# Two-depth hybrid attention network with mixture-of-experts over 256 tokens

A Trainium2 kernel in Tile, and a series of changes to it. Each change is traced through the code, then its result is given.

The kernel keeps 256 tokens of width 1024 in SBUF and runs `layer1` twice, then, for each depth, `layer2` and `moe`, each in a `phase` with its own SBUF and PSUM pools. Weight pieces arrive by DMA through a ring, are split on ScalarE and VectorE into `hi` and `lo` parts, and are multiplied in three TensorE products per step by `mm3`. In `layer2` several attention branches write head pairs into `og`, `finish` normalises them, and the `out` projection adds the residual through `c["alpha_i"]`. `_t` and `bank` pick a tag from the size and from `self.sub`, falling back to the plain tag where `TWO`, `ONE` or `MOE` has no suffixed key. Tile derives the waits from accesses to tiles, and a tile's slot returns after its last access.

## The inputs

The reference program's inputs, by name, type and shape:

~~~text
x: float32 [1, 256, 1024]
norm_g: float32 [2, 1024]
w_in: float32 [2, 1024, 8524]
gate_b: float32 [2, 3, 1024]
conv_w: float32 [2, 4, 1536]
a_log: float32 [2, 4]
dt_bias: float32 [2, 4]
dn_onorm: float32 [2, 128]
pool_w: float32 [2, 4, 128, 128]
pool_scale: float32 [2, 512]
q_norm: float32 [2, 128]
k_norm: float32 [2, 128]
w_branch: float32 [2, 3, 512, 1024]
w_out: float32 [2, 1024, 1024]
w_in_2: float32 [2, 1024, 4260]
b_forget_2: float32 [2, 4]
g_cq_2: float32 [2, 256]
g_ckv_2: float32 [2, 128]
w_uq_2: float32 [2, 256, 384]
w_ukv_2: float32 [2, 128, 512]
g_head_2: float32 [2, 16, 64]
w_out_2: float32 [2, 1024, 1024]
ln1_g_2: float32 [2, 1024]
ln1_b_2: float32 [2, 1024]
w_group_2: float32 [2, 1024, 4]
b_group_2: float32 [2, 4]
w_expert_2: float32 [2, 1024, 16]
b_expert_2: float32 [2, 16]
w1_2: float32 [2, 16, 1024, 512]
w3_2: float32 [2, 16, 1024, 512]
w2_2: float32 [2, 16, 512, 1024]
ln2_g_2: float32 [2, 1024]
ln2_b_2: float32 [2, 1024]
~~~

## The kernel

This version passes the check below. Parts that the changes do not touch are left out, as marked.

~~~python
import math
from contextlib import ExitStack, contextmanager
import numpy as np
import concourse.bass as bass
import concourse.tile as tile
from concourse import mybir
F32 = mybir.dt.float32
F32R = mybir.dt.float32r
BF16 = mybir.dt.bfloat16
I32 = mybir.dt.int32
AF = mybir.ActivationFunctionType
OP = mybir.AluOpType
AX = mybir.AxisListType
PSUM = bass.MemoryType.PSUM
T = 256
D = 1024
DEPTH = 2
NEG = -1.0e30
MARK = -3.0e38
SLOTS = 64
NE = 16
ALPHA = (2.0 * DEPTH) ** 0.25
THETA = 10000.0
TOPK = 64
MAGIC = 1597463007.0
RING = 6
ONE = dict(w4=14, w4s=2, w2=4, w2n=16, w2s=1, w1=14, w1s=3, hi=3, lo=3, pd=4, p=2, pn=2)
TWO = dict(w4=13, w4a=7, w2=4, w2a=10, w1=2, w1a=6, hi=3, lo=3, pd=3, p=2, pa=3)
MOE = dict(w4=14, w2=8, w1=8, w=8, p=8)
def _rope(half):
    j = np.arange(half, dtype=np.float32)
    inv = (np.float32(THETA) ** (-(j / np.float32(half)))).astype(np.float32)
    ang = np.arange(T, dtype=np.float32)[:, None] * inv[None, :]
    c, s = np.cos(ang), np.sin(ang)
    lay = lambda a: a.reshape(2, 128, 2 * half).transpose(1, 0, 2).reshape(128, 4 * half)
    return lay(np.concatenate([c, c], 1)), lay(np.concatenate([-s, s], 1))
def _consts():
    import ml_dtypes
    i = np.arange(128)
    f = {}
    f["ident"] = np.eye(128)
    f["ones"] = np.ones((128, 128))
    f["triu"] = (i[:, None] <= i[None, :]) * 1.0
    f["striu"] = (i[:, None] < i[None, :]) * 1.0
    f["stril"] = (i[:, None] > i[None, :]) * 1.0
    f["ntril"] = (i[:, None] >= i[None, :]) * -1.0
    f["nones"] = -np.ones((128, 128))
    f["bdones"] = (i[:, None] // 64 == i[None, :] // 64) * 1.0
    f["alpha_i"] = np.eye(128) * ALPHA
    f["ca"], f["sa"] = _rope(64)
    f["ci"], f["si"] = _rope(32)
    f["cm"], f["sm"] = _rope(16)
    f["slot"] = np.broadcast_to(np.arange(64.0), (128, 64))
    f["rev16"] = np.broadcast_to(16.0 - np.arange(16.0), (128, 16))
    f["rev4"] = np.broadcast_to(4.0 - np.arange(4.0), (128, 4))
    b = {}
    b["m1"] = ((i[:, None] // 2 == i[None, :] // 2) & (i[:, None] % 2 == 1) & (i[None, :] % 2 == 0)) * 1.0
    for s in (1, 2, 4, 8, 16, 32, 64):
        b["mt%d" % s] = ((i[:, None] // (2 * s) == i[None, :] // (2 * s)) & (i[:, None] // s % 2 == 0)
                         & (i[None, :] // s % 2 == 1)) * 1.0
    b["identb"] = np.eye(128)
    b["causal"] = np.where(i[None, :] <= i[:, None], 0.0, NEG)
    b["causal01"] = (i[None, :] <= i[:, None]) * 1.0
    b["sb_t"] = np.where(i[:, None] < i[None, :], 0.0, NEG)
    q = np.arange(T)[:, None]
# ... lines 66 to 89 left out
_FO, _FC, _BO, _BC, _BANDA, _BANDB = _consts()
_PV = {}
_W1 = {}
_W2 = {}
def _lay_t(w):
    k, n = w.shape
    return list(w.reshape(k // 128, 128, n // 128, 128).transpose(2, 1, 0, 3).reshape(n // 128, 128, k))
def _lay_n(w, kk):
    k, n = w.shape
    c = w.reshape(k // 128, 128, n).transpose(1, 0, 2)
    return [c[:, i:i + kk].reshape(128, -1) for i in range(0, k // 128, kk)]
def _pieces(groups, index):
    out = []
    for name, ps in groups:
        index[name] = (len(out), [p.shape[1] for p in ps])
        for p in ps:
            if p.shape[1] < 1024:
                p = np.concatenate([p, np.zeros((128, 1024 - p.shape[1]), p.dtype)], 1)
            out.append(p)
    return np.stack(out)
def _first_pieces(start, n):
    widths = {i0 + j: w for i0, ws in _W1.values() for j, w in enumerate(ws)}
    return [(i, widths[i]) for i in range(start, start + n)]
def arrays(inputs):
    cols = []
    def add(name, a):
        a = np.asarray(a).reshape(-1, 128)
        _PV[name] = (sum(c.shape[0] for c in cols), a.shape[0])
        cols.append(a)
# ... lines 119 to 132 left out
    for l in range(DEPTH):
# ... lines 134 to 156 left out
        g.append(("out", _lay_n(wo[:, 0:512], 2) + _lay_n(wo[:, 512:1024], 2)))
        p2.append(_pieces(g, _W2))
    a = {"c_f": _FC, "c_b": _BC, "band_a": _BANDA, "band_b": _BANDB, "pv": pv, "rv": rv, "wr": wr,
         "p1": np.stack(p1), "p2": np.stack(p2)}
    for n in ("x", "pool_w", "w_uq_2", "w_ukv_2", "w1_2", "w3_2", "w2_2"):
        a[n] = np.ascontiguousarray(inputs[n])
    return a
class K:
    def __init__(self, tc, ctx, I, out, stop=None):
        self.tc, self.nc, self.I, self.out, self.stop = tc, tc.nc, I, out, stop
        nc = tc.nc
        pool = lambda name, bufs, **k: ctx.enter_context(tc.tile_pool(name=name, bufs=bufs, **k))
        self.cp = pool("const", 1)
        self.xp = pool("xp", 1)
        self.sm = pool("small", 2)
        self.ring = pool("ring", RING)
        ld = nc.sync.dma_start
        const = lambda name, n, dt=F32: self.cp.tile([128, n], dt, name=name)
        self.x = self.xp.tile([128, 2, D], F32, name="x")
# ... lines 176 to 178 left out
        self.wr = self.cp.tile([128, DEPTH, 8, 20], F32, name="wr")
        self.early, self.loads, self.bufs = [], 0, ONE
        early = lambda n: self.early.extend(
            self.load(I["p1"][0, i, :, :w], w) for i, w in _first_pieces(len(self.early), n))
# ... lines 183 to 192 left out
            nc.gpsimd.dma_start(self.wr[:, l], I["wr"][l])
        self.c = {k: fc[:, o:o + n] for k, (o, n) in _FO.items()}
        self.b = {k: bc[:, o:o + n] for k, (o, n) in _BO.items()}
        self.pv = {k: pv[:, o:o + n] for k, (o, n) in _PV.items()}
        self.rv = []
        for l in range(DEPTH):
            o = l * (nr // DEPTH)
            cut = lambda a, b: rv[:, o + a:o + b]
            self.rv.append(dict(a_log=cut(0, 4), dt_bias=cut(4, 8), b_forget=cut(8, 12), b_route=cut(12, 32),
                                q_norm=cut(32, 160), k_norm=cut(160, 288)))
    @contextmanager
    def phase(self, name, bufs):
        with self.tc.tile_pool(name=name, bufs=1) as self.wp, \
                self.tc.tile_pool(name=name + "p", bufs=1, space=PSUM) as self.pp:
            self.bufs, self.sub, self.loads = bufs, "", 0
            yield
    def _t(self, tag, n, name, shape, dt):
        tag = tag + self.sub if tag + self.sub in self.bufs else tag
        t = self.wp.tile([128, n], dt, name=name, tag=tag, bufs=self.bufs[tag])
        if len(shape) < 2:
            return t
        t = t[:, :math.prod(shape)]
        letters = "abcd"[:len(shape)]
        return t.rearrange("p (%s) -> p %s" % (" ".join(letters), " ".join(letters)),
                           **dict(zip(letters[:-1], shape[:-1])))
    def w4(self, name, *shape, dt=F32):
        return self._t("w4", 1024, name, shape, dt)
    def w2(self, name, *shape, dt=F32):
        return self._t("w2", 512, name, shape, dt)
    def w1(self, name, *shape, dt=F32):
        return self._t("w1", 256, name, shape, dt)
    def big(self, name, n, dt=F32):
        ts = [self.w4(name, 4, T, dt=dt) for _ in range((n + 3) // 4)]
        return [ts[i // 4][:, i % 4] for i in range(n)]
    def s(self, name, *shape, bufs=2, dt=F32):
        return self.sm.tile([128] + list(shape), dt, name=name, bufs=bufs)
    def junk(self, n):
        return self.sm.tile([128, 256], BF16, name="junk", tag="junk" + self.sub, bufs=2)[:, :n]
    def bank(self, tag=None):
        if tag is None:
            tag = "p" + self.sub if "p" + self.sub in self.bufs else "p"
        return self.pp.tile([128, 512], F32, name=tag, tag=tag, bufs=self.bufs[tag])
    def dbank(self):
        return self.bank("pd")
    def bank4(self):
        return self.bank().rearrange("p (h n) -> p h n", h=4)
    def mm(self, out, lhsT, rhs, start, stop):
        self.nc.tensor.matmul(out, lhsT, rhs, start=start, stop=stop, skip_group_check=True)
    def mm3(self, out, lhsT, rhs, start, stop):
        self.mm(out, lhsT[0], rhs[0], start, False)
        self.mm(out, lhsT[0], rhs[1], False, False)
        self.mm(out, lhsT[1], rhs[0], False, stop)
    def tr(self, out, in_):
        n = in_.shape[0]
        self.nc.tensor.transpose(out, in_, self.c["ident"][:n, :n])
    def load(self, src, n=1024):
        more = self.bufs.get("w", 0)
        if self.loads % (RING + more) < RING:
            t = self.ring.tile([128, 1024], F32, name="w", tag="w")
        else:
            t = self.wp.tile([128, 1024], F32, name="w", tag="w", bufs=more)
        self.loads += 1
        self.nc.sync.dma_start(t[:, :n], src)
        return t[:, :n]
    def split(self, a, hi, lo):
        self.nc.scalar.copy(hi, a)
        self.nc.vector.tensor_tensor(lo, a, hi.bitcast(F32), op=OP.subtract)
    def piece(self, src, n):
        w = self.early.pop(0) if self.early else self.load(src, n)
        hi = self.wp.tile([128, 1024], F32R, name="hi", tag="hi", bufs=self.bufs["hi"])[:, :n]
        lo = self.wp.tile([128, 1024], F32R, name="lo", tag="lo", bufs=self.bufs["hi"])[:, :n]
        self.split(w, hi, lo)
        return hi, lo
    def group(self, blk, l, name):
        i0, ns = (_W1 if blk == 1 else _W2)[name]
        for j, n in enumerate(ns):
            yield self.piece(self.I["p%d" % blk][l, i0 + j, :, :n], n)
# ... lines 270 to 285 left out
    def proj_n(self, blk, l, name, act, n, use, extra=None):
        kk = len(act[0])
        k, g, ps = 0, 0, None
        for hi, lo in self.group(blk, l, name):
            c = hi.shape[1] // n
            v = [a.rearrange("p (k n) -> p k n", k=c) for a in (hi, lo)]
            for j in range(c):
                if k == 0:
# ... lines 294 to 297 left out
                for tb in range(2):
                    ts = slice(tb * 128, tb * 128 + 128)
                    self.mm3(ps[tb], (act[0][k][:, ts], act[1][k][:, ts]), (v[0][:, j], v[1][:, j]),
                             k == 0 and not extra, k == kk - 1)
                k += 1
                if k == kk:
# ... lines 304 to 306 left out
    def rsqrt(self, dst, a):
        V = self.nc.vector
        sh = list(a.shape)
        t = self.sm.tile(sh, F32, name="rsq_t", tag="rsq_t" + self.sub)
        h = self.sm.tile(sh, F32, name="rsq_h", tag="rsq_h" + self.sub)
        V.tensor_scalar(dst.bitcast(I32), a.bitcast(I32), -0.5, MAGIC, op0=OP.mult, op1=OP.add)
        V.tensor_scalar(h, a, -0.5, None, op0=OP.mult)
        for _ in range(3):
            V.tensor_tensor(t, dst, dst, op=OP.mult)
            V.tensor_tensor(t, t, h, op=OP.mult)
            V.scalar_tensor_tensor(dst, t, 1.5, dst, op0=OP.add, op1=OP.mult)
    def rstd(self, dst, a, scale, eps):
        self.nc.vector.tensor_scalar(a, a, scale, eps, op0=OP.mult, op1=OP.add)
        self.rsqrt(dst, a)
    def softplus(self, dst, src, shape):
        nc = self.nc
        t = self.s("sp", *shape)
        nc.scalar.activation(t, src, AF.Abs)
        nc.scalar.activation(t, t, AF.Exp, scale=-1.0)
        nc.scalar.activation(t, t, AF.Ln, bias=1.0)
        nc.vector.scalar_tensor_tensor(dst, src, 0.0, t, op0=OP.max, op1=OP.add)
    def affine(self, i, dst, ps, scale, bias):
        nc = self.nc
        if i % 2:
            if scale is None:
                nc.vector.tensor_copy(dst, ps)
            elif bias is None:
                nc.vector.tensor_scalar(dst, ps, scale, None, op0=OP.mult)
            else:
                nc.vector.tensor_scalar(dst, ps, scale, bias, op0=OP.mult, op1=OP.add)
        elif scale is None:
            nc.scalar.copy(dst, ps)
        elif bias is None:
            nc.scalar.activation(dst, ps, AF.Copy, scale=scale)
        else:
            nc.scalar.activation(dst, ps, AF.Identity, scale=scale, bias=bias)
    def transposed(self, src, name, scale=None, bias=None, keep=True):
        full = self.big(name, 8) if keep else None
        hi, lo = self.big(name + "h", 8, F32R), self.big(name + "l", 8, F32R)
        for c in range(8):
            ps = self.bank()[:, :T]
            for tb in range(2):
                self.tr(ps[:, tb * 128:(tb + 1) * 128], src[tb][:, c * 128:(c + 1) * 128])
            col = lambda a: None if a is None else a[:, c:c + 1]
            f = full[c] if keep else self.w1("trf")
            self.affine(c, f, ps, col(scale), col(bias))
            self.split(f, hi[c], lo[c])
        return full, (hi, lo)
    def rope(self, dst, src, cos, sin, half):
        V = self.nc.vector
        n = src.shape[1]
        bc = lambda a: a[:, None, :].to_broadcast([128, n, a.shape[1]])
        t = self.w2("ropet")[:, :n * 2 * half].rearrange("p (n d) -> p n d", n=n)
        V.tensor_tensor(t[:, :, :half], src[:, :, half:], bc(sin[:, :half]), op=OP.mult)
        V.tensor_tensor(t[:, :, half:], src[:, :, :half], bc(sin[:, half:]), op=OP.mult)
        V.tensor_tensor(dst, src, bc(cos), op=OP.mult)
        return t
    def softmax(self, ps, scale, dst):
        V = self.nc.vector
        mx = self.s("mx", 6, bufs=6)
        n = len(ps)
        for i, p in enumerate(ps):
# ... lines 369 to 377 left out
        for i, p in enumerate(ps):
            w = p.shape[1]
            self.nc.scalar.activation(dst[:, o:o + w], p, AF.Exp, bias=mx[:, 2:3], scale=scale,
                                      accum_out=mx[:, 3 + i:4 + i])
            o += w
        if n == 2:
            V.tensor_tensor(mx[:, 3:4], mx[:, 3:4], mx[:, 4:5], op=OP.add)
        V.reciprocal(mx[:, 5:6], mx[:, 3:4])
        V.tensor_scalar(dst, dst, mx[:, 5:6], None, op0=OP.mult)
    def layer1(self, l):
        nc, I, c, b = self.nc, self.I, self.c, self.b
        V, A = nc.vector, nc.scalar
        x = self.x
        pv = {k[:-1]: v for k, v in self.pv.items() if k.endswith(str(l)) and not k[:-1].endswith("_2")}
        rv = self.rv[l]
        bank, bank4, w1, w2, w4, s = self.bank, self.bank4, self.w1, self.w2, self.w4, self.s
        tok = lambda i: slice(i * 128, (i + 1) * 128)
        t4 = lambda name: w2(name, 4, 128)
        tab = {}
        for n in ("q", "k"):
            g = rv[n + "_norm"]
            tab[n] = (w1("tc" + n, 2, 128), w1("ts" + n, 2, 128))
            for j, tn in enumerate(("ca", "sa")):
                src = c[tn].rearrange("p (b n) -> p b n", b=2)
# ... lines 402 to 407 left out
        for tb in range(2):
            A.activation(h[tb], x[:, tb], AF.Square, accum_out=ss[:, tb:tb + 1])
        self.rstd(r, ss, 1.0 / D, 1e-6)
        for tb in range(2):
# ... lines 412 to 434 left out
        def conv(g, i, ps):
            y = z[g][:, i]
            tap = lambda j: cw[:, j * 12 + g * 4 + i:j * 12 + g * 4 + i + 1]
            A.activation(y, ps, AF.Copy, scale=tap(3))
            for j in (2, 1, 0):
                d = 3 - j
                V.scalar_tensor_tensor(y[:, d:], ps[:, :T - d], tap(j), y[:, d:], op0=OP.mult, op1=OP.add)
        def silu2(dst, src, t):
            A.activation(t, src, AF.Tanh, scale=0.5)
            V.scalar_tensor_tensor(dst, t, 1.0, src, op0=OP.add, op1=OP.mult)
# ... lines 445 to 493 left out
        LT, AT, TT, TN = [], [], [], []
        for ch in range(2):
# ... lines 496 to 508 left out
            L = t4("L")
# ... lines 510 to 603 left out
            def use(g, tb, ps):
                p4 = ps.rearrange("p (h n) -> p h n", h=4)
                for h in range(4):
                    A.activation(self.junk(128), p4[:, h], AF.Square, accum_out=s2[:, tb, h:h + 1])
                self.rstd(rr[n][:, tb], s2[:, tb], 1.0 / 128, 1e-6)
                d = t4("roped")
                t = self.rope(d, p4, tab[n][0][:, tb], tab[n][1][:, tb], 64)
                V.tensor_tensor(d, d, t, op=OP.add)
                if n == "k":
                    V.tensor_tensor(d, d, rr[n][:, tb, :, None].to_broadcast([128, 4, 128]), op=OP.mult)
                else:
                    V.tensor_scalar(rr[n][:, tb], rr[n][:, tb], 128.0 ** -0.5, None, op0=OP.mult)
                p2 = bank4()
                for h in range(4):
                    self.tr(p2[:, h], d[:, h])
                A.copy(sT[n][:, :, tok(tb)], p2)
# ... lines 620 to 623 left out
        for qb in range(2):
            S = 128 * (qb + 1)
# ... lines 626 to 668 left out
        def gates(n):
            gt[n] = self.big("gt", 8)
            pt("g%d" % n, lambda j, ps: A.activation(gt[n][j], ps, AF.Tanh, scale=0.5,
                                                     bias=hgb[:, n * 8 + j:n * 8 + j + 1]))
        def branch(n, br, last):
            act = ([br[0][:, j] for j in range(4)], [br[1][:, j] for j in range(4)])
            def use(i, ps):
                if n == 1:
                    V.scalar_tensor_tensor(mg[i], gt[n][i], 1.0, ps, op0=OP.add, op1=OP.mult)
                    return
                t = w1("mt")
                V.scalar_tensor_tensor(t, gt[n][i], 1.0, ps, op0=OP.add, op1=OP.mult)
                V.tensor_tensor(mg[i], mg[i], t, op=OP.add)
                if last:
                    self.split(mg[i], mgs[0][i], mgs[1][i])
            self.proj_t(1, l, "b%d" % n, act, use, per=2)
# ... lines 685 to 690 left out
        for qb in range(2):
# ... lines 692 to 696 left out
            mk = self.sm.tile([128, T], BF16, name=f"mk{qb}")
# ... lines 698 to 703 left out
        for h in range(4):
            pT = w2("pT")
            pst = bank()
            for qb in range(2):
                S = 128 * (qb + 1)
# ... lines 709 to 738 left out
        def use(hf, tb, ps):
            cs = slice(hf * 512, (hf + 1) * 512)
            V.scalar_tensor_tensor(x[:, tb, cs], ps, 0.5, x[:, tb, cs], op0=OP.mult, op1=OP.add)
        self.proj_n(1, l, "out", mgs, 512, use)
    def layer2(self, l, xT, xs):
        nc, I, c, b = self.nc, self.I, self.c, self.b
        V, A = nc.vector, nc.scalar
# ... lines 746 to 754 left out
        def pv_pair(g, parts):
            ps = bank()
            for j, lst in enumerate(parts):
                for i, (v, p, q0) in enumerate(lst):
                    self.mm(ps[j * 64:j * 64 + 64, q0:T], v, p, i == 0, i == len(lst) - 1)
            A.copy(og[g // 4][:, g % 4], ps[:, :T])
        def finish(o, g0):
            sq = w4("hsq", 4, T)
            V.tensor_tensor(sq, o, o, op=OP.mult)
            for i in (0, 2):
                ps = bank()
                p2 = ps.rearrange("p (h n) -> p h n", h=2)
                self.mm(p2, c["bdones"], sq[:, i:i + 2], True, True)
                V.tensor_scalar(sq[:, i:i + 2], p2, 1.0 / 64, 1e-6, op0=OP.mult, op1=OP.add)
            A.activation(sq, sq, AF.Ln)
            A.activation(sq, sq, AF.Exp, scale=-0.5)
            for i in range(4):
                V.scalar_tensor_tensor(o[:, i], o[:, i], gh[:, g0 + i:g0 + i + 1], sq[:, i], op0=OP.mult, op1=OP.mult)
            hi, lo = w4("ogh", 4, T, dt=F32R), w4("ogl", 4, T, dt=F32R)
            self.split(o, hi, lo)
            return hi, lo
        def heads(scale, logits, nbr=1):
            pts = []
            for j in range(2):
                pt_ = (w4("pt2")[:, :768], w2("pt1")[:, :384]) if nbr == 3 else (w2("pt")[:, :384],)
                at = lambda br: pt_[br // 2][:, (br % 2) * 384:(br % 2) * 384 + 384]
                for qb in range(2):
                    S = 128 * (qb + 1)
                    p = (w4 if nbr == 3 else w1)("p")[:, :nbr * S]
                    parts, o = [], 0
                    for n in ((2, 1) if nbr == 3 else (1,)):
                        ps = bank()[:, :n * S]
                        for i in range(n):
                            logits(j, qb, ps[:, i * S:i * S + S], o + i)
                        parts.append(ps)
                        o += n
                    self.softmax(parts, scale, p)
                    for br in range(nbr):
                        pst = bank()
                        for i in range(qb + 1):
                            self.tr(pst[:, tok(i)], p[:, br * S + i * 128:br * S + i * 128 + 128])
                        if qb:
                            A.copy(at(br)[:, 128:384], pst[:, 0:256])
                        else:
                            A.copy(at(br)[:, 0:128], pst[:, 0:128])
                pts.append([at(br) for br in range(nbr)])
            return pts
        def weigh(g, pts, values):
            parts = []
            for j in range(2):
                lst = []
                for br, p in enumerate(pts[j]):
                    lst.append((values(j, 0, br), p[:, 0:256], 0))
                    lst.append((values(j, 1, br), p[:, 256:384], 128))
                parts.append(lst)
            pv_pair(g, parts)
        def attend(g, scale, logits, values):
            weigh(g, heads(scale, logits), values)
        sbqk = w4("sbqk", 4, T)
        pt("sbqk", lambda i, ps: A.activation(sbqk[:, i], ps, AF.Copy, scale=0.125) if i < 2
           else V.tensor_copy(sbqk[:, i], ps))
        vv = w4("vv", 2, 512)
        pn("vv", 512, lambda g, tb, ps: A.copy(vv[:, tb], ps))
        self.sub = "a"
        for hp in range(2):
            parts = []
            for h in (2 * hp, 2 * hp + 1):
                q, k = sbqk[half(h), hp], sbqk[half(h), 2 + hp]
                ps = bank()
                self.mm(ps[:, 0:256], k[:, tok(0)], q, True, False)
                self.mm(ps[:, 256:384], k[:, tok(1)], q[:, tok(1)], False, False)
                z = ps[:, 0:384]
                a, e = w2("sba")[:, :384], w2("sbe")[:, :384]
                A.activation(a, z, AF.Abs)
                A.activation(a, a, AF.Exp, scale=-1.0)
                A.activation(a, a, AF.Ln, bias=1.0)
                V.scalar_tensor_tensor(a, z, 0.0, a, op0=OP.max, op1=OP.add)
                for o in (0, 256):
                    V.tensor_tensor(a[:, o:o + 128], a[:, o:o + 128], c["striu"], op=OP.mult)
                self.mm(ps[:, 0:256], c["ntril"], a[:, 0:256], False, False)
                self.mm(ps[:, 128:256], c["nones"], a[:, 256:384], False, False)
                self.mm(ps[:, 256:384], c["ntril"], a[:, 256:384], False, False)
                for o in (0, 256):
                    self.mm(ps[:, o:o + 128], b["identb"], b["sb_t"], False, o == 256)
                A.activation(e, z, AF.Exp)
                hc = slice(h * 64, h * 64 + 64)
                parts.append([(vv[:, 0, hc], e[:, 0:256], 0), (vv[:, 1, hc], e[:, 256:384], 128)])
            pv_pair(hp, parts)
        self.sub = ""
        lat = w4("lat", 2, 384)
        s2, rr, lf = s("ls2", 2, 2), s("lrr", 2, 2), s("lf", 2, 4)
        kr = s("kr", 2, 32)
        latT = w4("latT", 3, T)
        def use_mla(g, tb, ps):
            A.copy(lat[:, tb], ps[:, 0:384])
            V.tensor_tensor(lf[:, tb], ps[:, 416:420], rv["b_forget"], op=OP.add)
            t = self.rope(kr[:, tb:tb + 1], ps[:, None, 384:416], c["cm"][:, tb * 32:tb * 32 + 32],
                          c["sm"][:, tb * 32:tb * 32 + 32], 16)
            V.tensor_tensor(kr[:, tb:tb + 1], kr[:, tb:tb + 1], t, op=OP.add)
            A.activation(self.junk(256), lat[:, tb, 0:256], AF.Square, accum_out=s2[:, 0, tb:tb + 1])
            A.activation(self.junk(128), lat[:, tb, 256:384], AF.Square, accum_out=s2[:, 1, tb:tb + 1])
            p2 = bank()
            for i in range(3):
                self.tr(p2[:, tok(i)], lat[:, tb, tok(i)])
            for i in range(3):
                g_ = pv["g_cq"][:, i:i + 1] if i < 2 else pv["g_ckv"]
                A.activation(latT[:, i, tok(tb)], p2[:, tok(i)], AF.Copy, scale=g_)
        pn("mla", 420, use_mla)
        V.tensor_scalar(s2[:, 0], s2[:, 0], 0.5, None, op0=OP.mult)
        self.rstd(rr, s2, 1.0 / 128, 1e-6)
        fqk = w4("fqk", 4, T)
        pt("fqk", lambda i, ps: A.activation(fqk[:, i], ps, AF.Copy, scale=0.125) if i < 2
           else V.tensor_copy(fqk[:, i], ps))
        self.sub = "a"
        t = s("lst", 2, 4)
        V.tensor_scalar(lf, lf, -1.0, None, op0=OP.mult)
        self.softplus(t, lf, [2, 4])
        V.tensor_scalar(lf, t, -1.0, None, op0=OP.mult)
        for hp in range(2):
            uf = []
            for j in range(2):
                h = 2 * hp + j
                u = w1("uf")
                for ch in range(2):
                    V.tensor_scalar(u[:, tok(ch)], c["triu"], lf[:, ch, h:h + 1], None, op0=OP.mult)
                uf.append(u)
            def logits(j, qb, ps, br):
                h = 2 * hp + j
                self.mm(ps, fqk[half(h), hp, tok(qb)], fqk[half(h), 2 + hp, :128 * (qb + 1)], True, False)
                if qb:
                    self.mm(ps[:, 0:128], lf[:, 0, h:h + 1].to_broadcast([128, 128]), c["stril"], False, False)
                    self.mm(ps[:, 0:128], uf[j][:, tok(1)], c["ones"], False, False)
                self.mm(ps[:, tok(qb)], uf[j][:, tok(qb)], c["stril"], False, False)
                self.mm(ps[:, tok(qb)], b["identb"], b["causal"], False, True)
# ... lines 889 to 891 left out
        wkv = self.load(I["w_ukv_2"][l], 512)
        mq, mk, mv = w4("mq", 4, T), w4("mk", 4, T), w2("mv", 2, 256)
        for tb in range(2):
            ps = bank()
            for k in range(2):
                self.mm(ps[:, :384], latT[:, k, tok(tb)], wuq[:, k], k == 0, k == 1)
            q = w2("mqn")[:, :384].rearrange("p (h n) -> p h n", h=4)
            A.activation(q, ps[:, :384].rearrange("p (h n) -> p h n", h=4), AF.Copy, scale=rr[:, 0, tb:tb + 1])
            cm, sm = c["cm"][:, tb * 32:tb * 32 + 32], c["sm"][:, tb * 32:tb * 32 + 32]
            d = s("mqr", 4, 32)
            t = self.rope(d, q[:, :, 64:96], cm, sm, 16)
            V.tensor_tensor(q[:, :, 64:96], d, t, op=OP.add)
            ps = bank()
            self.mm(ps, latT[:, 2, tok(tb)], wkv, True, True)
            p4 = ps.rearrange("p (h n) -> p h n", h=4)
            kf = w2("mkn")[:, :384].rearrange("p (h n) -> p h n", h=4)
            A.activation(kf[:, :, 0:64], p4[:, :, 0:64], AF.Copy, scale=rr[:, 1, tb:tb + 1])
            V.tensor_scalar(mv[:, tb].rearrange("p (h n) -> p h n", h=4), p4[:, :, 64:128], rr[:, 1, tb:tb + 1],
                            None, op0=OP.mult)
            V.tensor_copy(kf[:, :, 64:96], kr[:, tb:tb + 1].to_broadcast([128, 4, 32]))
            for src, dst in ((q, mq), (kf, mk)):
                p2 = bank4()
                for h in range(4):
                    self.tr(p2[0:96, h], src[:, h])
                A.copy(dst[0:96, :, tok(tb)], p2[0:96])
        for hp in range(2):
            def logits(j, qb, ps, br):
                h = 2 * hp + j
                self.mm(ps, mq[0:96, h, tok(qb)], mk[0:96, h, :128 * (qb + 1)], True, False)
                self.mm(ps[:, tok(qb)], b["identb"], b["causal"], False, True)
            attend(4 + hp, 96.0 ** -0.5, logits, lambda j, i, br: mv[:, i, (2 * hp + j) * 64:(2 * hp + j) * 64 + 64])
        self.sub = ""
        dT = [w4("dqT", 4, T), w4("dqkT", 4, T), w4("dkT", 4, T)]
        dv = [w4("dv"), w4("dv")]
        def use_d(i):
            def f(g, tb, ps):
                if i < 3:
                    d = w2("droped", 8, 64)
                    t = self.rope(d, ps.rearrange("p (h n) -> p h n", h=8), c["ci"][:, tb * 64:tb * 64 + 64],
                                  c["si"][:, tb * 64:tb * 64 + 64], 32)
                    V.tensor_tensor(d, d, t, op=OP.add)
                    p2 = bank4()
                    for j in range(4):
                        self.tr(p2[:, j], d[:, 2 * j:2 * j + 2].rearrange("p a n -> p (a n)"))
                    A.copy(dT[i][:, :, tok(tb)], p2)
                else:
                    o = (i - 3) * 512
                    A.copy(dv[tb][:, o:o + ps.shape[1]], ps)
            return f
        rot = lambda m: dT[m // 4][:, m % 4]
        for i in range(3):
            pn("d%d" % i, 512, use_d(i))
        pts = []
        self.sub = "a"
        for hp in range(2):
            def logits(j, qb, ps, br):
                m = br * 2 + hp
                self.mm(ps, rot(m)[half(j), tok(qb)], rot(6 + m)[half(j), :128 * (qb + 1)], br in (0, 2), False)
                dm = b["dil%d" % br]
                self.mm(ps, b["identb"], dm[:, 128:384] if qb else dm[:, 0:128], False, br > 0)
            pts.append(heads(0.125, logits, 3))
        self.sub = ""
        for i in (3, 4):
            pn("d%d" % i, 512 if i < 4 else 256, use_d(i))
        self.sub = "a"
        for hp in range(2):
            def values(j, i, br):
                o = br * 256 + (2 * hp + j) * 64
                return dv[i][:, o:o + 64]
            weigh(6 + hp, pts[hp], values)
        f2 = finish(og[1], 4)
        self.sub = ""
        act = ([f[0][:, j] for f in (f1, f2) for j in range(4)], [f[1][:, j] for f in (f1, f2) for j in range(4)])
        def use(hf, tb, ps):
            A.copy(self.x[:, tb, hf * 512:(hf + 1) * 512], ps)
        def extra(hf, tb, ps):
            for k in range(4):
                self.mm(ps[:, tok(k)], xT[hf * 4 + k][:, tok(tb)], c["alpha_i"], k == 0, False)
        self.proj_n(2, l, "out", act, 512, use, extra)
        self.norm([self.x[:, 0], self.x[:, 1]])
    def norm(self, z):
        V = self.nc.vector
        st, mv, r, nm = self.s("bst", 2, 2, 6), self.s("bmv", 2, 2), self.s("brs", 2), self.s("bnm", 1)
        for tb in range(2):
            for i in range(2):
                V.bn_stats(st[:, tb, i], z[tb][:, i * 512:(i + 1) * 512])
            V.bn_aggr(mv[:, tb], st[:, tb])
        self.rstd(r, mv[:, :, 1], 1.0, 1e-5)
        V.scalar_tensor_tensor(nm, mv[:, 1, 0:1], -1.0, r[:, 1:2], op0=OP.mult, op1=OP.mult)
        self.nc.scalar.activation(z[1], z[1], AF.Identity, scale=r[:, 1:2], bias=nm)
        V.tensor_scalar(z[0], z[0], mv[:, 0, 0:1], r[:, 0:1], op0=OP.subtract, op1=OP.mult)
    def first_of(self, eq, rev, n, name):
        V = self.nc.vector
        V.tensor_tensor(eq, eq, rev[:, None, :].to_broadcast([128, 2, n]), op=OP.mult)
        m = self.s(name, 2, bufs=1)
        V.tensor_reduce(m, eq, axis=AX.X, op=OP.max)
        V.tensor_tensor(eq, eq, m[:, :, None].to_broadcast([128, 2, n]), op=OP.is_equal)
    def moe(self, l, zh, x1):
        tc, nc, I, c, b = self.tc, self.nc, self.I, self.c, self.b
        V, A_ = nc.vector, nc.scalar
        pv = {k[:-3]: v for k, v in self.pv.items() if k.endswith("_2" + str(l))}
        rv = self.rv[l]
        bank, w1, w2, w4 = self.bank, self.w1, self.w2, self.w4
        tok = lambda i: slice(i * 128, (i + 1) * 128)
        sm = lambda name, *sh: self.s("e" + name, *sh, bufs=1)
        zs = []
        for tb in range(2):
# ... lines 999 to 1034 left out
        A = sm("A", 2, 16)
# ... lines 1036 to 1134 left out
    def load_w(self, src, k):
        t = self.load(src.rearrange("(k p) n -> p k n", p=128) if k > 1 else src)
        return t.rearrange("p (k n) -> p k n", k=k)
    def overflow(self, l, cnt, G2, x1, ov):
        tc, nc, I = self.tc, self.nc, self.I
        V = nc.vector
        mx = self.sm.tile([128, 1], F32, name="mxc", bufs=1)
        mi = self.sm.tile([128, 1], I32, name="mxi", bufs=1)
# ... lines 1143 to 1147 left out
        g = self.sm.tile([128, 2, 1], F32, name="ovg", bufs=1)
        ht, y = self.w2("oht", 2, T), self.w2("oy")
        acc = [[self.bank() for _ in range(2)] for _ in range(2)]
        ps = self.bank().rearrange("p (a n) -> p a n", a=2)
        with tc.If(n > SLOTS):
            with tc.For_i(0, NE, 1) as e:
                V.tensor_copy(g, G2[:, :, bass.ds(e, 1)])
                for f in range(4):
# ... lines 1156 to 1175 left out
    def run(self):
        nc, tc = self.nc, self.tc
        out = self.out.rearrange("(b p) d -> p b d", p=128)
        fin = lambda y: [nc.sync.dma_start(out[:, i], y[i]) for i in range(2)]
        x = self.x
        with self.phase("one", ONE):
            for l in range(DEPTH):
                self.layer1(l)
                if self.stop == ("a", l):
                    return fin([x[:, 0], x[:, 1]])
        tok = [x[:, 0], x[:, 1]]
        aff = (None, None)
        for l in range(DEPTH):
            pv = {k[:-3]: v for k, v in self.pv.items() if k.endswith("_2" + str(l))}
            with self.phase(f"two{l}", TWO):
                xT, xs = self.transposed(tok, "xT", *aff)
                self.layer2(l, xT, xs)
            with self.phase(f"moe{l}", MOE):
                x1 = self.chan(tok, "x1", pv["ln1_g"], pv["ln1_b"])
                if self.stop == ("m", l):
                    return self.untranspose(x1, fin)
                self.moe(l, tok, x1)
                aff = (pv["ln2_g"], pv["ln2_b"])
                self.norm(tok)
                if self.stop == ("b", l) or l + 1 == DEPTH:
                    return self.untranspose(self.chan(tok, "xT", *aff), fin)
    def chan(self, src, name, scale, bias):
        full = self.big(name, 8)
        for c in range(8):
            ps = self.bank()[:, :T]
            for tb in range(2):
                self.tr(ps[:, tb * 128:(tb + 1) * 128], src[tb][:, c * 128:(c + 1) * 128])
            self.affine(c, full[c], ps, scale[:, c:c + 1], bias[:, c:c + 1])
        return full
    def untranspose(self, xT, fin):
        y = [self.w4("y0"), self.w4("y1")]
        for tb in range(2):
            for hf in range(2):
                ps = self.bank()
                for k in range(4):
                    self.tr(ps[:, k * 128:(k + 1) * 128], xT[hf * 4 + k][:, tb * 128:(tb + 1) * 128])
                (self.nc.scalar.copy if hf else self.nc.vector.tensor_copy)(y[tb][:, hf * 512:(hf + 1) * 512], ps)
        fin(y)
def kernel(**inputs):
    import concourse.bacc as _bacc
    from concourse.bass_utils import run_bass_kernel_spmd as _run
    nc = _bacc.Bacc("TRN2", target_bir_lowering=False, num_devices=1)
    host = arrays({k: np.asarray(v) for k, v in inputs.items()})
    aps = {}
    for name, a in host.items():
        aps[name] = nc.dram_tensor("in_" + name, a.shape, mybir.dt.from_np(a.dtype), kind="ExternalInput").ap()
    out = nc.dram_tensor("out_0", (1, T, D), F32, kind="ExternalOutput").ap()
    with tile.TileContext(nc) as tc, ExitStack() as ctx:
        K(tc, ctx, aps, out[0]).run()
    r = _run(nc, [{"in_" + k: v for k, v in host.items()}], core_ids=[0])
    return r.results[0]["out_0"]
~~~

## The check

Each version is built for the chip and then run in the instruction-level simulator with its race detector on. The run must end, and the outputs must be finite and agree with the reference within bounds. A version can fail by a data race (a PSUM bank conflict among them), a semaphore race, a deadlock, NaN or inf, wrong values, a read of memory that it has not written, or a refusal by the build. The simulator fills memory that was never written with NaN and refuses most reads of bytes that still belong to an earlier tile. Tile gives a tile its slot at its first write; tiles of one tag take their slots in the order in which the code first writes them, while other ready work may be reordered; a deadlock over slots is found when the kernel is built.

## Change 1, to the kernel above

~~~diff
--- before.py
+++ after.py
@@ -23,10 +23,11 @@
 THETA = 10000.0
 TOPK = 64
 MAGIC = 1597463007.0
-RING = 6
+RING = 5
+OUT_ORDER = (0, 1, 4, 5, 2, 3, 6, 7)
 ONE = dict(w4=14, w4s=2, w2=4, w2n=16, w2s=1, w1=14, w1s=3, hi=3, lo=3, pd=4, p=2, pn=2)
-TWO = dict(w4=13, w4a=7, w2=4, w2a=10, w1=2, w1a=6, hi=3, lo=3, pd=3, p=2, pa=3)
-MOE = dict(w4=14, w2=8, w1=8, w=8, p=8)
+TWO = dict(w4=11, w4b=5, w2=4, w2a=5, w2b=5, w1=2, w1a=6, w1b=4, w1o=16, hi=3, lo=3, pd=2, p=1, pa=2, pb=3)
+MOE = dict(w4=11, w2=6, w1=6, w=19, p=8)
 def _rope(half):
     j = np.arange(half, dtype=np.float32)
     inv = (np.float32(THETA) ** (-(j / np.float32(half)))).astype(np.float32)
@@ -50,6 +51,7 @@
     f["ca"], f["sa"] = _rope(64)
     f["ci"], f["si"] = _rope(32)
     f["cm"], f["sm"] = _rope(16)
+    f["eps"] = np.full((128, 1), 1e-6)
     f["slot"] = np.broadcast_to(np.arange(64.0), (128, 64))
     f["rev16"] = np.broadcast_to(16.0 - np.arange(16.0), (128, 16))
     f["rev4"] = np.broadcast_to(4.0 - np.arange(4.0), (128, 4))
~~~

The change shortens `RING` to 5, rewrites the slot counts in `TWO` and `MOE`, which drops `w4a` and adds several tags, and adds an `eps` constant and an `OUT_ORDER` tuple. Two things are to be checked: whether the 11 `w4` slots hold every `w4` tile alive at once in `layer2`, and whether `pd=2`, `p=1` and `pa=2` cover the PSUM banks held together there.

`self.sub` takes the values `""` and `"a"` in `layer2`, and the new `TWO` has no `w4a`, so `_t` puts every `w4` tile on the 11 plain slots. Alive when `use_d(2)` copies into `dT[2]`: `xT` 2, `xs` 4, `og[1]` 1, `dqT` and `dqkT` 2, and the `f1` pair 2, which no line from `wkv =` on assigns and `act` still reads. That is 11; `dkT` is the twelfth.

None of the 11 can leave. The three-branch `logits` reads `rot(m)` and `rot(6 + m)`, so no pass over `dqT` and `dqkT` ends without `dkT`. `og[1]`, `f1` and `xT` are read after that loop. `xs` is read until the `d4` projection, but `use_d(3)` copies into `dv`, also `w4` and behind `dkT`, so its two `pd` banks stay full and `d4` gets none.

For PSUM, `proj_n` fills `ps[0]` and `ps[1]`, two banks, and `parts` holds two under `pa=2`. With `p=1`, the bank `p2` of tb 0 waits for its copy into `dkT`, so the transposes of tb 1 wait behind it. The circle is closed and the kernel cannot be scheduled.

Verdict: it deadlocks.

Result: the version deadlocked.

~~~text
DeadlockException: Deadlock detected!
Tile p_8830 (needed by I-8831, InstMatmult from kernel.py::249) is waiting for a slot of tag 'p' (without tag= or offset=, a tile's tag is its name) of pool 'two0p' (bufs=1); all of that tag's slots are held by p_8818.
Tile dkT_8539 (needed by I-8823, InstTensorCopy from kernel.py::938) is waiting for a slot of tag 'w4' of pool 'two0' (bufs=11); all of that tag's slots are held by dqT_8537, dqkT_8538, og_7627, ogh_8344, ogl_8345, xT_7572, xT_7573, xTh_7574, xTh_7575, xTl_7576, xTl_7577.
Tile pd_9162 (needed by I-9164, InstMatmult from kernel.py::242) is waiting for a slot of tag 'pd' (without tag= or offset=, a tile's tag is its name) of pool 'two0p' (bufs=2); all of that tag's slots are held by pd_9086, pd_9087.
[cut]
~~~

## Change 2, to the kernel above

~~~diff
--- before.py
+++ after.py
@@ -942,7 +942,6 @@
         for i in range(3):
             pn("d%d" % i, 512, use_d(i))
         pts = []
-        self.sub = "a"
         for hp in range(2):
             def logits(j, qb, ps, br):
                 m = br * 2 + hp
~~~

The change removes the `self.sub = "a"` that preceded the three-branch `heads` loop in `layer2`, so that loop draws on the plain tags. Two things are to be checked: whether the 13 `w4` slots hold `pt2` and `p` beside the other `w4` tiles still alive, and whether the four `w2` slots hold every `pt1` until `weigh` has read it.

`self.sub = ""` stands before `dT =`, so the three-branch `heads` now takes the tags `w4`, `w2` and `p`. Alive under `w4` as it starts: `xT` 2, `xs` 4, `og[1]` 1, `dT` 3, which is 10 of 13. The pass hp 0 leaves two `pt2`, read only by the later `weigh(6 + hp, pts[hp], values)`: 12. At hp 1, j 0, qb 0, `softmax` writes `p`: 13. The copy into `at(br)` then needs a third `pt2`, the fourteenth tile.

`p` leaves after its three transposes. Branches 0 and 1 both land in `pt2` (`br // 2` is 0), so their `pst` hold both `p` banks until that copy, and branch 2 has no bank. `dT` is needed by the logits that follow. `xs` waits for `d4`: `dv` comes behind `pt2` in `w4`, so `d3` keeps two of three `pd` banks and `d4` gets one of its two. Nothing can move.

Under `w2`, two passes of two heads make four `pt1`, and `use_d(3)` and `use_d(4)` take no `w2`. Four slots hold those, but the `w4` circle stops the build.

Verdict: it deadlocks.

Result: the version deadlocked.

~~~text
DeadlockException: Deadlock detected!
Tile pd_9163 (needed by I-9167, InstMatmult from kernel.py::240) is waiting for a slot of tag 'pd' (without tag= or offset=, a tile's tag is its name) of pool 'two0p' (bufs=3); all of that tag's slots are held by pd_9086, pd_9087, pd_9162.
Tile hi_9296 (needed by I-9298, InstTensorCopy from kernel.py::258) is waiting for a slot of tag 'hi' (without tag= or offset=, a tile's tag is its name) of pool 'two0' (bufs=3); all of that tag's slots are held by hi_9158, hi_9190, hi_9268.
Tile w_9414 (needed by I-9415, InstDMACopy from kernel.py::255) is waiting for a slot of tag 'w' (without tag= or offset=, a tile's tag is its name) of pool 'ring' (bufs=6); all of that tag's slots are held by w_9294, w_9312, w_9330, w_9350, w_9378, w_9396.
[cut]
~~~

## Change 3, to the kernel above

This one passes the check and is taken as given; a later change starts from it.

~~~diff
--- before.py
+++ after.py
@@ -24,8 +24,8 @@
 TOPK = 64
 MAGIC = 1597463007.0
 RING = 6
-ONE = dict(w4=14, w4s=2, w2=4, w2n=16, w2s=1, w1=14, w1s=3, hi=3, lo=3, pd=4, p=2, pn=2)
-TWO = dict(w4=13, w4a=7, w2=4, w2a=10, w1=2, w1a=6, hi=3, lo=3, pd=3, p=2, pa=3)
+ONE = dict(w4=14, w4s=2, w2=4, w2n=14, w2s=1, w1=14, w1s=3, hi=3, lo=3, pd=3, p=2, pn=2)
+TWO = dict(w4=17, w2=6, w2a=8, w1=6, w1a=6, hi=4, lo=4, pd=3, p=2, pa=3)
 MOE = dict(w4=14, w2=8, w1=8, w=8, p=8)
 def _rope(half):
     j = np.arange(half, dtype=np.float32)
@@ -815,7 +815,6 @@
            else V.tensor_copy(sbqk[:, i], ps))
         vv = w4("vv", 2, 512)
         pn("vv", 512, lambda g, tb, ps: A.copy(vv[:, tb], ps))
-        self.sub = "a"
         for hp in range(2):
             parts = []
             for h in (2 * hp, 2 * hp + 1):
@@ -840,22 +839,22 @@
                 hc = slice(h * 64, h * 64 + 64)
                 parts.append([(vv[:, 0, hc], e[:, 0:256], 0), (vv[:, 1, hc], e[:, 256:384], 128)])
             pv_pair(hp, parts)
-        self.sub = ""
         lat = w4("lat", 2, 384)
         s2, rr, lf = s("ls2", 2, 2), s("lrr", 2, 2), s("lf", 2, 4)
         kr = s("kr", 2, 32)
         latT = w4("latT", 3, T)
         def use_mla(g, tb, ps):
-            A.copy(lat[:, tb], ps[:, 0:384])
+            lat = w2("lat")
+            A.copy(lat[:, :384], ps[:, 0:384])
             V.tensor_tensor(lf[:, tb], ps[:, 416:420], rv["b_forget"], op=OP.add)
             t = self.rope(kr[:, tb:tb + 1], ps[:, None, 384:416], c["cm"][:, tb * 32:tb * 32 + 32],
                           c["sm"][:, tb * 32:tb * 32 + 32], 16)
             V.tensor_tensor(kr[:, tb:tb + 1], kr[:, tb:tb + 1], t, op=OP.add)
-            A.activation(self.junk(256), lat[:, tb, 0:256], AF.Square, accum_out=s2[:, 0, tb:tb + 1])
-            A.activation(self.junk(128), lat[:, tb, 256:384], AF.Square, accum_out=s2[:, 1, tb:tb + 1])
+            A.activation(self.junk(256), lat[:, 0:256], AF.Square, accum_out=s2[:, 0, tb:tb + 1])
+            A.activation(self.junk(128), lat[:, 256:384], AF.Square, accum_out=s2[:, 1, tb:tb + 1])
             p2 = bank()
             for i in range(3):
-                self.tr(p2[:, tok(i)], lat[:, tb, tok(i)])
+                self.tr(p2[:, tok(i)], lat[:, tok(i)])
             for i in range(3):
                 g_ = pv["g_cq"][:, i:i + 1] if i < 2 else pv["g_ckv"]
                 A.activation(latT[:, i, tok(tb)], p2[:, tok(i)], AF.Copy, scale=g_)
@@ -865,7 +864,6 @@
         fqk = w4("fqk", 4, T)
         pt("fqk", lambda i, ps: A.activation(fqk[:, i], ps, AF.Copy, scale=0.125) if i < 2
            else V.tensor_copy(fqk[:, i], ps))
-        self.sub = "a"
         t = s("lst", 2, 4)
         V.tensor_scalar(lf, lf, -1.0, None, op0=OP.mult)
         self.softplus(t, lf, [2, 4])
@@ -920,7 +918,6 @@
                 self.mm(ps, mq[0:96, h, tok(qb)], mk[0:96, h, :128 * (qb + 1)], True, False)
                 self.mm(ps[:, tok(qb)], b["identb"], b["causal"], False, True)
             attend(4 + hp, 96.0 ** -0.5, logits, lambda j, i, br: mv[:, i, (2 * hp + j) * 64:(2 * hp + j) * 64 + 64])
-        self.sub = ""
         dT = [w4("dqT", 4, T), w4("dqkT", 4, T), w4("dkT", 4, T)]
         dv = [w4("dv"), w4("dv")]
         def use_d(i):
@@ -942,7 +939,6 @@
         for i in range(3):
             pn("d%d" % i, 512, use_d(i))
         pts = []
-        self.sub = "a"
         for hp in range(2):
             def logits(j, qb, ps, br):
                 m = br * 2 + hp
@@ -950,17 +946,14 @@
                 dm = b["dil%d" % br]
                 self.mm(ps, b["identb"], dm[:, 128:384] if qb else dm[:, 0:128], False, br > 0)
             pts.append(heads(0.125, logits, 3))
-        self.sub = ""
         for i in (3, 4):
             pn("d%d" % i, 512 if i < 4 else 256, use_d(i))
-        self.sub = "a"
         for hp in range(2):
             def values(j, i, br):
                 o = br * 256 + (2 * hp + j) * 64
                 return dv[i][:, o:o + 64]
             weigh(6 + hp, pts[hp], values)
         f2 = finish(og[1], 4)
-        self.sub = ""
         act = ([f[0][:, j] for f in (f1, f2) for j in range(4)], [f[1][:, j] for f in (f1, f2) for j in range(4)])
         def use(hf, tb, ps):
             A.copy(self.x[:, tb, hf * 512:(hf + 1) * 512], ps)
~~~

## Change 4, to the kernel above

This one passes the check and is taken as given; a later change starts from it.

~~~diff
--- before.py
+++ after.py
@@ -202,8 +202,8 @@
                                 q_norm=cut(32, 160), k_norm=cut(160, 288)))
     @contextmanager
     def phase(self, name, bufs):
-        with self.tc.tile_pool(name=name, bufs=1) as self.wp, \
-                self.tc.tile_pool(name=name + "p", bufs=1, space=PSUM) as self.pp:
+        with self.tc.tile_pool(name=name, bufs=1, reuse_waits="tile") as self.wp, \
+                self.tc.tile_pool(name=name + "p", bufs=1, space=PSUM, reuse_waits="tile") as self.pp:
             self.bufs, self.sub, self.loads = bufs, "", 0
             yield
     def _t(self, tag, n, name, shape, dt):
@@ -335,12 +335,12 @@
             else:
                 nc.vector.tensor_scalar(dst, ps, scale, bias, op0=OP.mult, op1=OP.add)
         elif scale is None:
-            nc.scalar.copy(dst, ps)
+            return nc.scalar.copy(dst, ps)
         elif bias is None:
-            nc.scalar.activation(dst, ps, AF.Copy, scale=scale)
+            return nc.scalar.activation(dst, ps, AF.Copy, scale=scale)
         else:
-            nc.scalar.activation(dst, ps, AF.Identity, scale=scale, bias=bias)
-    def transposed(self, src, name, scale=None, bias=None, keep=True):
+            return nc.scalar.activation(dst, ps, AF.Identity, scale=scale, bias=bias)
+    def transposed(self, src, name, scale=None, bias=None, keep=True, table=None):
         full = self.big(name, 8) if keep else None
         hi, lo = self.big(name + "h", 8, F32R), self.big(name + "l", 8, F32R)
         for c in range(8):
~~~

## Change 5, to the kernel above

~~~diff
--- before.py
+++ after.py
@@ -815,7 +815,6 @@
            else V.tensor_copy(sbqk[:, i], ps))
         vv = w4("vv", 2, 512)
         pn("vv", 512, lambda g, tb, ps: A.copy(vv[:, tb], ps))
-        self.sub = "a"
         for hp in range(2):
             parts = []
             for h in (2 * hp, 2 * hp + 1):
@@ -840,7 +839,6 @@
                 hc = slice(h * 64, h * 64 + 64)
                 parts.append([(vv[:, 0, hc], e[:, 0:256], 0), (vv[:, 1, hc], e[:, 256:384], 128)])
             pv_pair(hp, parts)
-        self.sub = ""
         lat = w4("lat", 2, 384)
         s2, rr, lf = s("ls2", 2, 2), s("lrr", 2, 2), s("lf", 2, 4)
         kr = s("kr", 2, 32)
@@ -865,7 +863,6 @@
         fqk = w4("fqk", 4, T)
         pt("fqk", lambda i, ps: A.activation(fqk[:, i], ps, AF.Copy, scale=0.125) if i < 2
            else V.tensor_copy(fqk[:, i], ps))
-        self.sub = "a"
         t = s("lst", 2, 4)
         V.tensor_scalar(lf, lf, -1.0, None, op0=OP.mult)
         self.softplus(t, lf, [2, 4])
@@ -920,7 +917,6 @@
                 self.mm(ps, mq[0:96, h, tok(qb)], mk[0:96, h, :128 * (qb + 1)], True, False)
                 self.mm(ps[:, tok(qb)], b["identb"], b["causal"], False, True)
             attend(4 + hp, 96.0 ** -0.5, logits, lambda j, i, br: mv[:, i, (2 * hp + j) * 64:(2 * hp + j) * 64 + 64])
-        self.sub = ""
         dT = [w4("dqT", 4, T), w4("dqkT", 4, T), w4("dkT", 4, T)]
         dv = [w4("dv"), w4("dv")]
         def use_d(i):
@@ -942,7 +938,6 @@
         for i in range(3):
             pn("d%d" % i, 512, use_d(i))
         pts = []
-        self.sub = "a"
         for hp in range(2):
             def logits(j, qb, ps, br):
                 m = br * 2 + hp
@@ -950,17 +945,14 @@
                 dm = b["dil%d" % br]
                 self.mm(ps, b["identb"], dm[:, 128:384] if qb else dm[:, 0:128], False, br > 0)
             pts.append(heads(0.125, logits, 3))
-        self.sub = ""
         for i in (3, 4):
             pn("d%d" % i, 512 if i < 4 else 256, use_d(i))
-        self.sub = "a"
         for hp in range(2):
             def values(j, i, br):
                 o = br * 256 + (2 * hp + j) * 64
                 return dv[i][:, o:o + 64]
             weigh(6 + hp, pts[hp], values)
         f2 = finish(og[1], 4)
-        self.sub = ""
         act = ([f[0][:, j] for f in (f1, f2) for j in range(4)], [f[1][:, j] for f in (f1, f2) for j in range(4)])
         def use(hf, tb, ps):
             A.copy(self.x[:, tb, hf * 512:(hf + 1) * 512], ps)
~~~

The change removes the shown `self.sub` switches from `layer2` and leaves the counts in `TWO` as they were, so those stretches use the plain tags. Two things are to be checked: whether two `w1` slots cover both `uf` tiles and the `p` tile that `heads` writes while they are alive, and whether 13 `w4` slots hold every `w4` tile alive together in the three-branch part.

With the switches gone, `w1("uf")` and the `p` of a one-branch `heads` both resolve to `w1`, which has two slots. Each pass of the `fqk` loop writes two `uf` tiles before any attention: both slots are taken. The first `softmax` of the pass then writes `p` with its `AF.Exp` activation, a third `w1` tile.

A slot returns when `uf[0]` is last read, in `logits` for j 0, qb 1, at `uf[j][:, tok(qb)]`. That call writes a new `bank()`. In code order the `pst` of qb 0 stands before it on the tag `p`, and first writes on a tag keep code order. That `pst` is first written by the transpose of `p`, which has no slot. So `p` waits for `uf[0]`, `uf[0]` for the qb 1 bank, that bank for `pst`, and `pst` for `p`. The free second bank does not help.

Under `w4`, the three-branch part holds `xT` and `xs` 6, `og[1]` 1, the `f1` pair 2 and `dT` 3, which is 12 of 13. `p` and `pt2` make 14, a second fault. Its banks follow those of the `fqk` loop in code, so the `w1` circle stops the build first.

Verdict: it deadlocks.

Result: the version deadlocked.

~~~text
DeadlockException: Deadlock detected!
Tile p_8185 (needed by I-8193, InstActivation from kernel.py::380) is waiting for a slot of tag 'w1' of pool 'two0' (bufs=2); all of that tag's slots are held by uf_8178, uf_8181.
Tile pd_8647 (needed by I-8651, InstMatmult from kernel.py::240) is waiting for a slot of tag 'pd' (without tag= or offset=, a tile's tag is its name) of pool 'two0p' (bufs=3); all of that tag's slots are held by pd_8548, pd_8549, pd_8646.
Tile hi_8698 (needed by I-8700, InstTensorCopy from kernel.py::258) is waiting for a slot of tag 'hi' (without tag= or offset=, a tile's tag is its name) of pool 'two0' (bufs=3); all of that tag's slots are held by hi_8642, hi_8662, hi_8680.
[cut]
~~~

## Change 6, on top of change 4

This one passes the check and is taken as given; a later change starts from it.

~~~diff
--- before.py
+++ after.py
@@ -25,7 +25,7 @@
 MAGIC = 1597463007.0
 RING = 6
 ONE = dict(w4=14, w4s=2, w2=4, w2n=16, w2s=1, w1=14, w1s=3, hi=3, lo=3, pd=4, p=2, pn=2)
-TWO = dict(w4=13, w4a=7, w2=4, w2a=10, w1=2, w1a=6, hi=3, lo=3, pd=3, p=2, pa=3)
+TWO = dict(w4=11, w4a=5, w4b=6, w2=4, w2a=6, w2b=4, w1=2, w1a=4, hi=3, lo=3, pd=2, p=1, pa=2, pb=2)
 MOE = dict(w4=14, w2=8, w1=8, w=8, p=8)
 def _rope(half):
     j = np.arange(half, dtype=np.float32)
@@ -202,8 +202,8 @@
                                 q_norm=cut(32, 160), k_norm=cut(160, 288)))
     @contextmanager
     def phase(self, name, bufs):
-        with self.tc.tile_pool(name=name, bufs=1, reuse_waits="tile") as self.wp, \
-                self.tc.tile_pool(name=name + "p", bufs=1, space=PSUM, reuse_waits="tile") as self.pp:
+        with self.tc.tile_pool(name=name, bufs=1) as self.wp, \
+                self.tc.tile_pool(name=name + "p", bufs=1, space=PSUM) as self.pp:
             self.bufs, self.sub, self.loads = bufs, "", 0
             yield
     def _t(self, tag, n, name, shape, dt):
@@ -349,7 +349,11 @@
                 self.tr(ps[:, tb * 128:(tb + 1) * 128], src[tb][:, c * 128:(c + 1) * 128])
             col = lambda a: None if a is None else a[:, c:c + 1]
             f = full[c] if keep else self.w1("trf")
-            self.affine(c, f, ps, col(scale), col(bias))
+            r = self.affine(c, f, ps, col(scale), col(bias))
+            if c == 0 and table:
+                p = self.nc.scalar.preload_act_table_set(table)
+                self.tc.add_manual_dep(p.ins, r.ins.name, mybir.DependencyInfo(
+                    mybir.DependencyClass.NoSync, mybir.DependencyReason.DATA), reason="table")
             self.split(f, hi[c], lo[c])
         return full, (hi, lo)
     def rope(self, dst, src, cos, sin, half):
@@ -942,7 +946,7 @@
         for i in range(3):
             pn("d%d" % i, 512, use_d(i))
         pts = []
-        self.sub = "a"
+        self.sub = "b"
         for hp in range(2):
             def logits(j, qb, ps, br):
                 m = br * 2 + hp
@@ -953,7 +957,7 @@
         self.sub = ""
         for i in (3, 4):
             pn("d%d" % i, 512 if i < 4 else 256, use_d(i))
-        self.sub = "a"
+        self.sub = "b"
         for hp in range(2):
             def values(j, i, br):
                 o = br * 256 + (2 * hp + j) * 64
@@ -1188,7 +1192,7 @@
         for l in range(DEPTH):
             pv = {k[:-3]: v for k, v in self.pv.items() if k.endswith("_2" + str(l))}
             with self.phase(f"two{l}", TWO):
-                xT, xs = self.transposed(tok, "xT", *aff)
+                xT, xs = self.transposed(tok, "xT", *aff, table="natural_log_exp_and_others")
                 self.layer2(l, xT, xs)
             with self.phase(f"moe{l}", MOE):
                 x1 = self.chan(tok, "x1", pv["ln1_g"], pv["ln1_b"])
~~~

## Change 7, on top of change 6

~~~diff
--- before.py
+++ after.py
@@ -25,7 +25,7 @@
 MAGIC = 1597463007.0
 RING = 6
 ONE = dict(w4=14, w4s=2, w2=4, w2n=16, w2s=1, w1=14, w1s=3, hi=3, lo=3, pd=4, p=2, pn=2)
-TWO = dict(w4=11, w4a=5, w4b=6, w2=4, w2a=6, w2b=4, w1=2, w1a=4, hi=3, lo=3, pd=2, p=1, pa=2, pb=2)
+TWO = dict(w4=13, w4a=7, w2=4, w2a=10, w1=2, w1a=6, hi=3, lo=3, pd=3, p=2, pa=3)
 MOE = dict(w4=14, w2=8, w1=8, w=8, p=8)
 def _rope(half):
     j = np.arange(half, dtype=np.float32)
~~~

The change puts the earlier `TWO` counts back, with no tag ending in `b`, while `layer2` keeps `self.sub = "b"` around the three-branch part. Two things are to be checked: whether the 13 `w4` slots hold `pt2` and `p` beside every other `w4` tile alive then, and whether the two `p` banks cover the `parts` and `pst` banks that `heads` holds at once.

`TWO` has no key ending in `b`, so under `self.sub = "b"` both `_t` and `bank` fall back to `w4`, `w2` and `p`. When the three-branch loop starts, `w4` carries `xT` 2, `xs` 4, `og[1]` 1 and `dT` 3: 10 of 13. After hp 0, two `pt2` remain for `weigh`: 12. At hp 1, j 0, qb 0 the `softmax` output `p` takes slot 13, and the first copy into `at(br)` asks for a fourteenth, the third `pt2`.

Under `p`, `parts` is two banks, one with two branches and one with one, and both are free once `softmax` has read them. The transposes for branches 0 and 1 then fill both banks. Each copies into `pt2`, which has no slot, so branch 2 has no bank and `p` is never fully read.

No other holder can leave. `dT` is read by the logits that follow, `og[1]` and `xT` by later code. `xs` is read by `d4`, whose second `pd` bank waits: `d3` keeps two of three until `dv`, behind `pt2` in `w4`, is written. `pt2` waits for `p`, `p` for a bank, and the banks for `pt2`: a deadlock.

Verdict: it deadlocks.

Result: the version deadlocked.

~~~text
DeadlockException: Deadlock detected!
Tile pd_9164 (needed by I-9168, InstMatmult from kernel.py::240) is waiting for a slot of tag 'pd' (without tag= or offset=, a tile's tag is its name) of pool 'two0p' (bufs=3); all of that tag's slots are held by pd_9087, pd_9088, pd_9163.
Tile hi_9297 (needed by I-9299, InstTensorCopy from kernel.py::258) is waiting for a slot of tag 'hi' (without tag= or offset=, a tile's tag is its name) of pool 'two0' (bufs=3); all of that tag's slots are held by hi_9159, hi_9191, hi_9269.
Tile w_9415 (needed by I-9416, InstDMACopy from kernel.py::255) is waiting for a slot of tag 'w' (without tag= or offset=, a tile's tag is its name) of pool 'ring' (bufs=6); all of that tag's slots are held by w_9295, w_9313, w_9331, w_9351, w_9379, w_9397.
[cut]
~~~

## Change 8, on top of change 3

~~~diff
--- before.py
+++ after.py
@@ -844,17 +844,16 @@
         kr = s("kr", 2, 32)
         latT = w4("latT", 3, T)
         def use_mla(g, tb, ps):
-            lat = w2("lat")
-            A.copy(lat[:, :384], ps[:, 0:384])
+            A.copy(lat[:, tb], ps[:, 0:384])
             V.tensor_tensor(lf[:, tb], ps[:, 416:420], rv["b_forget"], op=OP.add)
             t = self.rope(kr[:, tb:tb + 1], ps[:, None, 384:416], c["cm"][:, tb * 32:tb * 32 + 32],
                           c["sm"][:, tb * 32:tb * 32 + 32], 16)
             V.tensor_tensor(kr[:, tb:tb + 1], kr[:, tb:tb + 1], t, op=OP.add)
-            A.activation(self.junk(256), lat[:, 0:256], AF.Square, accum_out=s2[:, 0, tb:tb + 1])
-            A.activation(self.junk(128), lat[:, 256:384], AF.Square, accum_out=s2[:, 1, tb:tb + 1])
+            A.activation(self.junk(256), lat[:, tb, 0:256], AF.Square, accum_out=s2[:, 0, tb:tb + 1])
+            A.activation(self.junk(128), lat[:, tb, 256:384], AF.Square, accum_out=s2[:, 1, tb:tb + 1])
             p2 = bank()
             for i in range(3):
-                self.tr(p2[:, tok(i)], lat[:, tok(i)])
+                self.tr(p2[:, tok(i)], lat[:, tb, tok(i)])
             for i in range(3):
                 g_ = pv["g_cq"][:, i:i + 1] if i < 2 else pv["g_ckv"]
                 A.activation(latT[:, i, tok(tb)], p2[:, tok(i)], AF.Copy, scale=g_)
~~~

The change makes `use_mla` write and read slices of the outer `w4` tile `lat` again, in place of a `w2` tile per call. Two things are to be checked: whether the 17 `w4` slots still cover every tile alive at once in `layer2` with `lat` among them, and whether each `lat[:, tb]` range that the squares and transposes read is written first by the same call.

`w4("lat", 2, 384)` takes one slot at its first write, the `A.copy` of tb 0, and is last read by the transposes of tb 1. Around it `xT` 2, `xs` 4, `og[0]`, `sbqk`, `vv`, `latT` and `fqk` make 11, so `lat` is the twelfth of 17. The peak comes later, in the three-branch `heads`: `xT` and `xs` 6, `og[1]` 1, the `f1` pair 2, `dT` 3, four `pt2` and one `p`, which is exactly 17. `lat` is long released there. The `p` of qb 0 leaves once its three `pst` are written, and their copies go into a `pt2` that finds a slot free at the first copy and, for branch 2, a `pt1` within `w2=6`, so the `p` of qb 1 follows in the slot that `p` leaves.

In `use_mla`, `A.copy(lat[:, tb], ps[:, 0:384])` writes all 384 columns of row `tb`. The squares read 0 to 256 and 256 to 384, and the transposes read `tok(0)`, `tok(1)` and `tok(2)`, again 0 to 384, of the same `tb`. Every read lies inside that call's write. All of it is one tile, so Tile orders the ScalarE copy before the ScalarE squares and the TensorE transposes. `w2` loses one tile per call and gains none.

Verdict: it passes the check.

Result: the version passed the check.

## Change 9, to the kernel above

~~~diff
--- before.py
+++ after.py
@@ -926,8 +926,9 @@
         def use_d(i):
             def f(g, tb, ps):
                 if i < 3:
-                    d = w2("droped", 8, 64)
-                    t = self.rope(d, ps.rearrange("p (h n) -> p h n", h=8), c["ci"][:, tb * 64:tb * 64 + 64],
+                    d, src = w2("droped", 8, 64), w2("dsrc", 8, 64)
+                    A.copy(src, ps.rearrange("p (h n) -> p h n", h=8))
+                    t = self.rope(d, src, c["ci"][:, tb * 64:tb * 64 + 64],
                                   c["si"][:, tb * 64:tb * 64 + 64], 32)
                     V.tensor_tensor(d, d, t, op=OP.add)
                     p2 = bank4()
@@ -942,7 +943,7 @@
         for i in range(3):
             pn("d%d" % i, 512, use_d(i))
         pts = []
-        self.sub = "a"
+        self.sub = "b"
         for hp in range(2):
             def logits(j, qb, ps, br):
                 m = br * 2 + hp
~~~

The change copies the projection from PSUM into a `w2` tile `dsrc` before `rope` in `use_d`, and sets `self.sub` to `"b"` for the three-branch `heads` loop. Two things are to be checked: whether four `w2` slots cover `droped`, `dsrc` and `ropet` across overlapping calls, and whether the tags that `"b"` resolves to in `TWO` hold `pt2` and `p` beside the tiles already alive.

Each `use_d` call with `i < 3` first writes `dsrc`, then `ropet` and `droped` inside `rope`: three `w2` tiles of four. The next call's `dsrc` may take the fourth. The earlier tiles are freed by the three products in `rope`, the add and the transposes of `d`, none of which asks for a `w2` slot beyond those three, so this place drains. The PSUM read is legal: the Trainium skill's page "PSUM — Partial Sum Buffer" lets ScalarE read PSUM.

`TWO` has no key ending in `b`, so `"b"` resolves to `w4`, `w2` and `p`. Alive under `w4` are `xT` 2, `xs` 4, `og[1]` 1 and `dT` 3: 10. Two `pt2` of hp 0, kept for `weigh`, and the first `p` of hp 1 make 13 of 13. The next `pt2` finds no slot.

`p` is released after three transposes. The `pst` of branches 0 and 1 hold both `p` banks, waiting to be copied into `pt2`, so branch 2 cannot be transposed. `dT` is needed by later logits. `xs` is needed by `d4`, which gets one `pd` bank while `d3` keeps two, waiting for `dv` behind `pt2`. No holder can move, and the build deadlocks.

Verdict: it deadlocks.

Result: the version deadlocked.

~~~text
DeadlockException: Deadlock detected!
Tile pd_9175 (needed by I-9179, InstMatmult from kernel.py::240) is waiting for a slot of tag 'pd' (without tag= or offset=, a tile's tag is its name) of pool 'two0p' (bufs=3); all of that tag's slots are held by pd_9098, pd_9099, pd_9174.
Tile hi_9308 (needed by I-9310, InstTensorCopy from kernel.py::258) is waiting for a slot of tag 'hi' (without tag= or offset=, a tile's tag is its name) of pool 'two0' (bufs=3); all of that tag's slots are held by hi_9170, hi_9202, hi_9280.
Tile w_9426 (needed by I-9427, InstDMACopy from kernel.py::255) is waiting for a slot of tag 'w' (without tag= or offset=, a tile's tag is its name) of pool 'ring' (bufs=6); all of that tag's slots are held by w_9306, w_9324, w_9342, w_9362, w_9390, w_9408.
[cut]
~~~
